# A change to a kernel

A Trainium2 kernel in raw Bass. Each change is traced through the code before it is run; then its result is given, and at the end why.

## The inputs

From the reference program:

~~~python
D_MODEL = 1024
BATCH = 1
SEQ = 256
DEPTH = 1
CTX_LEN = 256
GRID_W = 64
D_CONV = 1024
CONV_W = 3
N_Q_HEADS = 8
N_KV_HEADS = 2
HEAD_DIM = 128
GROUP = N_Q_HEADS // N_KV_HEADS
ROPE_THETA = 10000.0
D_FF = 2816
Q_BLOCK = 128
EPS = 1e-6
N_MOD = 9
Q_W = N_Q_HEADS * HEAD_DIM
KV_W = N_KV_HEADS * HEAD_DIM
PIECE_WIDTHS = (D_CONV, D_CONV, D_CONV, Q_W, KV_W, KV_W, 2 * D_MODEL)
D_IN = int(sum(PIECE_WIDTHS))
SPLITS = tuple(int(s) for s in np.cumsum(PIECE_WIDTHS)[:-1])
DEPTH_2 = 2
CHUNK = 64
A_HEADS = 4
A_WIDTH = D_MODEL
A_HEAD_DIM = A_WIDTH // A_HEADS
CONV_WIDTH = 4
B_HEADS = 8
B_WIDTH = D_MODEL
B_HEAD_DIM = B_WIDTH // B_HEADS
SB_BLOCK = 128
POOL_WINDOWS = (2, 4, 8, 16)
C_GROUPS = len(POOL_WINDOWS)
C_WIDTH = 2 * D_MODEL
C_GROUP_DIM = C_WIDTH // C_GROUPS
N_EVEN = (DEPTH_2 + 1) // 2
N_ODD = DEPTH_2 // 2
EVEN_SPLITS = [A_WIDTH] * 5 + [A_HEADS] * 2 + [B_WIDTH] * 4
EVEN_IN = sum(EVEN_SPLITS)
EVEN_OUT = A_WIDTH + B_WIDTH
ODD_IN = 2 * C_WIDTH
def setup_inputs(seed=0):
    out = dict(first_inputs(seed))
    for name, value in second_inputs(seed + 1).items():
        if name != "x":
            out[name + "_2"] = value
    return out
def setup_inputs(seed=0):
    import zlib
    import numpy as np
    out = dict(_drawn_inputs(seed))
    spreads = {}
    factors = {'q_norm_g': 8.0,
     'k_norm_g': 8.0,
     'post_norm_g_2': 2.909,
     'bias_i_2': 64.0,
     'head_norm_g_2': 4.2}
    for name, (base, spread) in spreads.items():
        noise = np.random.default_rng([zlib.crc32(name.encode()), seed]).standard_normal(out[name].shape)
        drawn = base * np.exp(spread * noise) if base else spread * noise
        out[name] = __import__('jax').numpy.asarray(drawn.astype(out[name].dtype))
    for name, factor in factors.items():
        out[name] = (out[name] * factor).astype(out[name].dtype)
    return out
~~~

## The kernel

This version passes the check below. Parts that the changes do not touch are left out, as marked.

~~~python
from contextlib import ExitStack
from dataclasses import dataclass, field
import numpy as np
import concourse.bass as bass
from concourse import mybir
F32 = mybir.dt.float32
F32R = mybir.dt.float32r
ALU = mybir.AluOpType
ACT = mybir.ActivationFunctionType
AX = mybir.AxisListType.X
D = 1024
T = 256
DFF = 2816
EPS = 1e-6
NEG = -1e30
WR = 6
SR = 4
LOOK = 3
NS = 6
LANES = 3
VEC = {}
_at = 0
for _name, _n in (("n1", 8), ("n2", 8), ("n3", 8), ("fin", 8), ("pre0", 8), ("pre1", 8), ("post0", 8),
# ... lines 24 to 26 left out
    _at += _n
# ... lines 28 to 38 stand in the diff
    def put(name, a):
# ... lines 40 to 44 left out
    perm = np.zeros((128, 128), np.float32)
    perm[swap, p] = 1.0
# ... lines 47 to 51 left out
    sel = np.zeros((128, 4, 128), np.float32)
# ... lines 53 to 58 left out
    col = (t % 64).astype(np.float32)[None, :] * inv[:, None]
    put("cos", np.concatenate([np.cos(row), np.cos(row), np.cos(col), np.cos(col)], 0).astype(np.float32))
    put("sin", np.concatenate([-np.sin(row), np.sin(row), -np.sin(col), np.sin(col)], 0).astype(np.float32))
    cnt = []
    for w in (2, 4, 8, 16):
        cnt += [1.0 / (i + 1) for i in range(w - 1)]
    put("cnt", np.tile(np.array(cnt, np.float32)[None, :], (128, 1)))
    put("eps", np.full((128, 1), EPS, np.float32))
    put("ee", np.full((128, 1), EPS * EPS, np.float32))
    hot = np.zeros((128, 4, 4), np.float32)
# ... lines 69 to 73 left out
class Gemm:
    kind: str
    i: int
    g: int
    w: object
    r0: int
    nk: int
    c0: int
    cols: tuple
    turned: bool
    first: bool
    tiles: list = field(default_factory=list)
# ... lines 86 to 100 left out
class Plan:
    def __init__(self, w):
        self.w = w
        self.seq, self.loads, self.chunks = [], [], []
        self.tile_end, self.tile_free, self.chunk_end = [], [], []
# ... lines 106 to 116 stand in the diff
    def up(self, name, n=1):
        self.count[name] = self.count.get(name, 0) + n
        return name, self.count[name]
    def at(self, name):
        return self.count.get(name, 0)
    def step(self, kind, **kw):
        s = Step(kind, **kw)
        self.seq.append(s)
        return s
    def bank(self, freed):
        b = 4 + self.uses % 3
        self.uses += 1
        before = self.bank_free.get(b)
        self.bank_free[b] = freed
        return b, before
    def load(self, src, nk, freed):
        self.loads.append((src, nk, freed))
        return len(self.loads) - 1
    def tick(self):
        while self.back:
            i = self.turn % min(LANES, len(self.back))
            try:
                next(self.back[i])
                self.turn = i + 1
                return
            except StopIteration:
                self.back.pop(i)
                self.turn = i
    def drain(self):
        while self.back:
# ... lines 147 to 157 stand in the diff
             "v": "ve", "cg": "cge", "vc": "vce", "bg": "bge", "gt": "gte", "mc": "mce", "ga": "gae", "ma": "mae",
             "res": "rse", "eq": "cve", "ek": "cve", "ev": "eve", "eo": "eoe", "ez": "eze", "sq": "sqe", "sk": "ske",
             "sv": "sve", "sz": "sze", "p0": "p0e", "p1": "p1e", "op": "ope", "oz": "oze", "om": "ome"}
    def gemm(self, kind, i, wt, r0, nk, c0, cols, turned=True, g=0, first=False, norm=False):
        n_tiles = 2 if turned else (cols[1] - cols[0]) // 128
        gm = Gemm(kind, i, g, wt, r0, nk, c0, cols, turned, first)
# ... lines 164 to 169 left out
        def run():
            base = len(self.tile_end)
            gm.tiles = list(range(base, base + n_tiles))
            for _ in gm.tiles:
                self.tile_end.append(0)
                self.tile_free.append(self.up(self.EVICT[kind]))
# ... lines 176 to 182 stand in the diff
                        self.marks += 1
                        self.tile_end[t] = self.marks
                else:
                    self.marks += 1
# ... lines 187 to 193 stand in the diff
                    self.step("opp", gemm=gm)
# ... lines 195 to 198 left out
        for _ in range(2 if nk > 8 else 1):
            if self.mods:
                self.mod_part(*self.mods.pop(0))
    def chunk(self, src, m):
        j = len(self.chunks)
# ... lines 204 to 240 stand in the diff
        if pooled:
            self.up("pa", 5)
# ... lines 243 to 279 stand in the diff
            self.gemm("q", i, WIN, 0, 8, 3072 + 256 * i, LAT, first=i == 0)
# ... lines 281 to 298 left out
        self.call(self.drain)
        for i in range(4):
            self.gemm("ma", i, w["w_branch_attn"], 0, 8, 256 * i, (0, T), first=i == 0)
        self.call(self.stats, "s3")
# ... lines 303 to 309 stand in the diff
        self.call(self.norm, 4)
        self.call(lambda: self.back.append(self.final_x()))
        WAB = w["w_in_ab_2"]
        parts = []
        for c in range(2):
            src = WAB[c * 512:c * 512 + 512, 5120:5248].rearrange("(t p) c -> p t c", p=128)
# ... lines 316 to 358 left out
    def norm(self, n, scale=0, row=0):
        if scale:
# ... lines 361 to 367 stand in the diff
        if i == 0:
            self.stats("s6", False)
        self.step("post", a=i)
# ... lines 371 to 391 stand in the diff
                self.call(self.stats, "s2" if n == 1 else "s4")
# ... lines 393 to 400 left out
        todo = None
# ... lines 402 to 483 left out
        for _ in range(5):
# ... lines 485 to 493 left out
        for _ in range(3):
# ... lines 495 to 498 left out
        for _ in range(3):
# ... lines 500 to 505 left out
def build_program(nc, w, out):
# ... lines 507 to 513 stand in the diff
                 "ezt eze sqe ske sve szt sze m1 m1p m1t m2 m2p m3 m3p m4 m4p md1 md2 mhh m5 m5s m5p m5r m6 zh zl "
# ... lines 515 to 521 stand in the diff
        C = sbuf(ctx, "C", [128, NCON])
        X = sbuf(ctx, "X", [128, 8, 512])
# ... lines 524 to 531 stand in the diff
        MOD = sbuf(ctx, "MOD", [128, 72, 2])
# ... lines 533 to 547 stand in the diff
            VV = sbuf(st, "VV", [128, 4, T])
            MC = sbuf(st, "MC", [128, 8, T])
            U = sbuf(st, "U", [128, 2, T + 2])
# ... lines 551 to 558 stand in the diff
            CV = sbuf(st, "CV", [128, 3, T + 3])
# ... lines 560 to 566 stand in the diff
        ES = AC0[:, :, :].rearrange("p a b -> p (a b)")
        def vec(name, i=0, n=1):
            return V[:, VEC[name][0] + i:VEC[name][0] + i + n]
        def con(name, a=0, b=None, rows=128):
            s, e = CON[name]
            return C[0:rows, s + a:(e if b is None else s + b)]
        def mod(i, k, v):
            return MOD[:, 8 * i + k, v:v + 1]
        def parts(j):
            n, m = plan.chunks[j]
            cols = plan.loads[n][0].shape[2]
# ... lines 578 to 580 left out
        NORMED = {1: 0, 2: 16, 3: 32, 4: 40, 5: 48}
# ... lines 582 to 589 stand in the diff
            if s < 2:
# ... lines 591 to 607 stand in the diff
            sp.wait_ge(S["out"], 16 * 8)
        @block.tensor
        def _(pe):
            def ones(name, i):
                sq0, pa0, on0, nb = stat[name]
                n = WIDE[name]
                if name == "s6":
                    slot, parts_ = i % 3, 8
                    pe.wait_ge(S["sq"], sq0 + i + 1)
                else:
                    slot, parts_ = (0, 2, 1)[i], 3
                    if i == 0:
                        pe.wait_ge(S["pa"], pa0 + 5)
                    else:
                        pe.wait_ge(S["sq"], sq0 + 6 + i)
                if i == 0 and nb:
                    pe.wait_ge(S[nb[0]], nb[1])
                pe.matmul(NB[:, 0:n], con("one"), SQ[:, slot, 0:n], start=i == 0, stop=i == parts_ - 1) \
                    .then_inc(S["on"], 1)
            def chunk(s):
# ... lines 628 to 635 left out
                for j, t in enumerate(gm.tiles):
# ... lines 637 to 640 left out
                    for k in range(s.nk):
# ... lines 642 to 666 left out
                        if kk == gm.nk - 1 or (k == s.nk - 1 and j == len(gm.tiles) - 1):
                            mm.then_inc(S["g"], 1)
# ... lines 669 to 673 left out
            for s in seq:
                ps = P[:, s.bank, :]
                if s.free is not None and s.kind not in ("g0", "g1"):
# ... lines 677 to 682 stand in the diff
                        n = s.load + r
                        pe.wait_ge(SW[n % WR], 16 * (n // WR + 1))
                        for k in range(4):
                            kk = 4 * r + k
                            mm = pe.matmul(ps[0:2, 0:256], SC[:, 2 * kk:2 * kk + 2], W[:, n % WR, k, :],
# ... lines 688 to 711 stand in the diff
                        for i in range(6, 8):
# ... lines 713 to 720 left out
                elif s.kind == "qa":
                    for i in range(4):
                        n = 4 * s.a + i
                        pe.wait_ge(S["qs"], n + 1)
# ... lines 725 to 730 stand in the diff
                              rows_of(s.a), start=True, stop=True).then_inc(S["qb"], 1)
                elif s.kind == "rope":
                    ap = head(s.a, s.b)[0]
                    pe.wait_ge(S["qn"], s.c)
                    pe.matmul(ps[:, 0:T], con("perm"), ap, start=True, stop=True).then_inc(S["rm"], 1)
# ... lines 736 to 832 left out
                elif s.kind == "k2":
# ... lines 834 to 836 left out
                    for j, p in enumerate((ps, P[:, s.bank2, :])):
# ... lines 838 to 842 left out
                        pe.matmul(p[:, 128:256], v[:, 1, j * 128:j * 128 + 128], zz[:, T:384], start=False, stop=True) \
# ... lines 844 to 850 stand in the diff
                    pool.wait_ge(S["sq"], sq0 + k + 1)
                    if k > 1:
                        pool.wait_ge(S["pa"], pa0 + k - 1)
                    pool.tensor_tensor(SQ[:, 0, 0:n], SQ[:, 0, 0:n], SQ[:, 1 + (k - 1) % 2, 0:n], ALU.add) \
                        .then_inc(S["pa"], 1)
        @block.scalar
        def _(act):
            own = 0
            def square(name, k, *srcs):
                sq0, pa0, on0, _ = stat[name]
                if name == "s6":
                    slot = k % 3
                    act.wait_ge(S["on"], on0 + max(0, k - 2))
                else:
                    slot = 0 if k == 0 else 1 + (k - 1) % 2
                    if k >= 3:
                        act.wait_ge(S["pa"], pa0 + k - 2)
                    elif on0:
                        act.wait_ge(S["on"], on0)
                    if k == 1 and name == "s3":
                        act.wait_ge(S["qh"], 12)
                    if k == 1 and name == "s5":
                        act.wait_ge(S["m5p"], 4)
                c = 0
                for src, scale in srcs:
                    n = src.shape[1]
                    sq = act.activation(SQ[:, slot, c:c + n], src, ACT.Square, scale=scale)
                    c += n
                sq.then_inc(S["sq"], 1)
# ... lines 880 to 887 left out
            def evict(s):
# ... lines 889 to 893 left out
                for j, t in enumerate(gm.tiles):
# ... lines 895 to 999 left out
                    elif kind == "op":
# ... lines 1001 to 1004 left out
                        act.activation(PV[:, 3 * (c % 2), 16:16 + T], ps, ACT.Copy).then_inc(S["ope"], 1)
                    elif kind == "oz":
                        if g:
                            act.wait_ge(S["ome"], 4 * (g - 1) + k + 1)
                        act.activation(OZ[:, k, :], ps, ACT.Silu).then_inc(S["oze"], 1)
                    elif kind == "om":
                        c = 4 * g + k
                        act.wait_ge(S["ome"], c + 1)
# ... lines 1013 to 1019 stand in the diff
                ps = P[:, s.bank, :]
                if s.kind == "split":
                    n, _ = plan.chunks[s.chunk]
                    a, h, _ = parts(s.chunk)
                    act.wait_ge(SW[n % WR], 16 * (n // WR + 1))
                    if s.chunk >= SR:
                        act.wait_ge(S["g"], plan.chunk_end[s.chunk - SR])
# ... lines 1027 to 1041 stand in the diff
                elif s.kind == "norm":
                    name = HALF[s.a]
                    act.wait_ge(S["on"], stat[name][2] + (8 if name == "s6" else 3))
# ... lines 1045 to 1068 left out
                elif s.kind == "qa":
                    for i in range(4):
                        ap, _, _, (name, v) = head(s.a, i)
                        n = 4 * s.a + i
                        act.wait_ge(S[name], v)
# ... lines 1074 to 1080 stand in the diff
                        .then_inc(S["qr"], 1)
# ... lines 1082 to 1188 left out
        def _(dve):
            own = 0
            def base(n, k, q, cols, scale, r):
                if q >= NS:
                    dve.wait_ge(S["nl"], NORMED[n] + q - NS + 1)
                dve.scalar_tensor_tensor(TS[:, q % NS, 0:T], X[:, k, cols[0]:cols[1]], scale, r, ALU.mult, ALU.mult) \
                    .then_inc(S["nt"], 1)
# ... lines 1196 to 1203 left out
            def evict(s):
# ... lines 1205 to 1208 left out
                for j, t in enumerate(gm.tiles):
# ... lines 1210 to 1249 left out
                    elif kind == "ma":
                        x = X[:, k, 0:T]
                        dve.wait_ge(S["gae"], k + 1)
                        dve.scalar_tensor_tensor(x, x, 1.0, ps, ALU.add, ALU.mult).then_inc(S["mae"], 1)
# ... lines 1254 to 1260 stand in the diff
                        c, ch = 4 * i + 2 * (kind == "ek") + j, (8 if kind == "ek" else 0) + k
                        u, y = CV[:, c % 3, :], TS[:, c % 4, 0:T]
                        dve.wait_ge(S["cve"], c + 1)
                        for m in range(3):
                            if m:
                                dve.wait_ge(S["dv"], own)
# ... lines 1267 to 1291 left out
                        dve.tensor_tensor(y[:, 0:m], cv[:, cur, 16:16 + m], con("cnt", off, off + m), ALU.mult) \
# ... lines 1293 to 1332 left out
            for s in seq:
                ps = P[:, s.bank, :]
                if s.kind == "split":
                    a, h, l = parts(s.chunk)
                    dve.wait_ge(S["wh"], s.chunk + 1)
                    dve.tensor_tensor(l, a, h.bitcast(F32), ALU.subtract).then_inc(S["wl"], 1)
                elif s.kind == "ck":
                    if s.k0 == 0 and s.gemm.first and s.gemm.kind == "q":
                        dve.memset(U[:, :, :], 0.0).then_inc(S["uz"], 1)
                    elif s.k0 == 0 and s.gemm.first and s.gemm.kind == "op" and s.gemm.g == 0:
                        dve.wait_ge(S["g"], end["p0"])
                        dve.memset(PV[:, :, :], 0.0).then_inc(S["pvz"], 1)
# ... lines 1345 to 1422 stand in the diff
                elif s.kind == "norm":
                    if s.a == 4:
                        r2 = RS[:, 0, 256:512]
                        dve.wait_ge(S["tw"], 1)
                        dve.tensor_copy(r2, NB[:, T:2 * T]).then_inc(S["dv"], 1)
                        own += 1
                        dve.tensor_tensor(AM[:, 2, 1, :], vec("fin", 0, 8), vec("pre0", 0, 8), ALU.mult) \
                            .then_inc(S["am"], 1)
# ... lines 1431 to 1491 left out
                    dve.tensor_tensor(tmp, ps[:, 0:T], con("sin"), ALU.mult).then_inc(S["ro"], 1)
                    dve.wait_ge(S["qn"], s.c)
                    dve.tensor_tensor(ap, ap, con("cos"), ALU.mult).then_inc(S["dv"], 1)
# ... lines 1495 to 1531 left out
                        dve.scalar_tensor_tensor(lf, lf, 0.0, t2, ALU.min, ALU.subtract).then_inc(S["dv"], 1)
# ... lines 1533 to 1539 left out
                        dve.tensor_copy(G[:, 4, 128:384], t2).then_inc(S["dv"], 1)
# ... lines 1541 to 1546 left out
                        dve.tensor_scalar(g4, g4, 0.0, -1.0, ALU.max, ALU.mult).then_inc(S["dv"], 1)
# ... lines 1548 to 1564 left out
                    dve.tensor_tensor(wt[:, 0:128], ps[:, 0:128], con("nca"), ALU.add)
                    dve.tensor_tensor(wt[:, 256:384], ps[:, 128:256], con("nca"), ALU.add).then_inc(S["m1t"], 1)
# ... lines 1567 to 1615 left out
                        dve.tensor_copy(zz, p).then_inc(S["dv"], 1)
# ... lines 1617 to 1621 left out
                            dve.tensor_tensor(zz[:, a:a + 128], zz[:, a:a + 128], con("nst"), ALU.add)
                        dve.wait_ge(S["k1"], 2 * n + j + 1)
                        for a in (0, T):
                            td = dve.tensor_tensor(ln[:, a:a + 128], ln[:, a:a + 128], con("m01"), ALU.mult)
# ... lines 1626 to 1680 left out
def kernel(**inputs):
# ... lines 1682 to 1684 left out
    arrays = {}
# ... lines 1686 to 1691 stand in the diff
    arrays["ctxt"] = np.ascontiguousarray(np.asarray(inputs["ctx"])[0].T)
# ... lines 1693 to 1698 left out
~~~

## The check

Each version is built for the chip and then run in the instruction-level simulator with its race detector on. The run must end, and the outputs must be finite and agree with the reference within bounds. A version can fail by a data race, a semaphore race, a deadlock, NaN or inf, wrong values, a read of memory that it has not written, or a refusal by the build. The simulator fills memory that was never written with NaN and refuses most reads of bytes that still belong to an earlier tile. The race detector takes semaphore waits and drains, with what follows from them, as order. Queue order serves between TensorE's matmuls and transposes, except in the row-tile case below; on another engine it does not order a compute instruction's write after an earlier compute instruction's read, whatever the distance. It also counts as data races, when nothing orders them, two engines on one PSUM bank and 32-partition quadrant, reads included; two matmuls from different row tiles of one tiling mode into one bank and quadrant; and two Pool instructions in which different Q7 cores both read or both write the same 16 partitions, the cores being counted from each operand's start partition. A wait on an engine's compute instruction covers its earlier compute instructions. Most reads of SBUF or PSUM bytes last written under another tensor's name are refused, padding included.

## Change 1, to the kernel above

~~~diff
--- before.py
+++ after.py
@@ -28,11 +28,12 @@
 NVEC = _at
 CON = {}
 _at = 0
-for _name, _n in (("id", 128), ("one", 128), ("perm", 128), ("tri", 128), ("m01", 128), ("nst", 128),
-                  ("nca", 128), ("sel", 512), ("cos", 256), ("sin", 256), ("cnt", 26), ("eps", 1), ("ee", 1),
-                  ("hot", 16)):
+for _name, _n in (("id", 128), ("one", 128), ("eps", 1), ("ee", 1), ("hot", 16), ("cnt", 26), ("perm", 128),
+                  ("tri", 128), ("m01", 128), ("nst", 128), ("nca", 128), ("sel", 512), ("cos", 256), ("sin", 256)):
     CON[_name] = (_at, _at + _n)
     _at += _n
+    if _name == "cnt":
+        EARLY = _at
 NCON = _at
 def constants():
     c = np.zeros((128, NCON), np.float32)
@@ -106,11 +107,11 @@
         self.count, self.marks, self.nsplit = {}, 0, 0
         self.bank_free, self.uses = {}, 0
         self.back, self.turn = [], 0
-        self.mods, self.mod_busy, self.mod_done = [], [], set()
-        self.stat, self.nb_free, self.of = {}, None, {}
+        self.mods = []
+        self.stat, self.nb_free = {}, None
         self.end = {}
         self.ready = set()
-        self.prog, self.goal, self.raw_done = [], 0, set()
+        self.prog = []
         self.build()
         for run in self.prog:
             run()
@@ -147,11 +148,8 @@
             self.tick()
     def call(self, fn, *args):
         self.prog.append(lambda: fn(*args))
-    def gone(self, n):
-        return n < 0 or n in self.raw_done or (n in self.of and self.of[n] < self.nsplit)
     def split_to(self, n):
-        self.goal = max(self.goal, min(n, len(self.chunks)))
-        while self.nsplit < self.goal and all(self.gone(i - WR) for i in range(self.chunks[self.nsplit][0] + 1)):
+        while self.nsplit < len(self.chunks) and self.chunks[self.nsplit][0] <= n:
             self.step("split", chunk=self.nsplit)
             self.nsplit += 1
     EVICT = {"fa1": "sil1", "fb1": "hm1", "fx1": "xu1", "fa2": "sil2", "fb2": "hm2", "fx2": "xu2", "q": "qe", "k": "ke",
@@ -176,7 +174,8 @@
             for k0, m, j in parts:
                 while kind == "p0" and first and not {("z", k) for k in range(k0, k0 + m)} <= self.ready:
                     self.tick()
-                self.split_to(j + 1)
+                n = self.chunks[j][0]
+                self.split_to(n + LOOK)
                 last = k0 + m == nk
                 if last:
                     for t in gm.tiles:
@@ -187,7 +186,7 @@
                 self.chunk_end[j] = self.marks
                 self.step("ck", gemm=gm, k0=k0, nk=m, chunk=j, a=int(last))
                 if not (norm and last):
-                    self.split_to(j + LOOK + 2)
+                    self.split_to(n + LOOK + 1)
                 if last and kind in ("eq", "ek"):
                     self.step("cvt", gemm=gm)
                 if last and kind == "op":
@@ -204,37 +203,89 @@
         n = self.load(src, m, [("wh", j + 1), ("wl", j + 1)])
         self.chunks.append((n, m))
         self.chunk_end.append(0)
-        self.of[n] = j
         return j
     def mod_list(self, gs):
         for g in gs:
             for k in range(8):
                 self.mods.append((g, k, 2 if g < 5 else 1))
+    def mod_load(self, g, k):
+        i = (g - 1) * 8 + k
+        src = self.w["w_modt"][i * 128:i * 128 + 128, :].rearrange("p (t c) -> p t c", t=4)
+        return self.load(src, 4, [("md", i + 1)])
     def mod_part(self, g, k, nv):
-        src = self.w["w_mod"][k * 128:k * 128 + 128, g * 1024:g * 1024 + 1024].rearrange("p (t c) -> p t c", c=256)
-        n = self.load(src, 4, [("md", 8 * (g - 2) + k + 1)])
+        n = self.mod_load(g, k)
         def run():
-            if k == 0:
-                while self.mod_busy:
-                    self.tick()
+            self.split_to(n + LOOK)
             self.step("mp", a=g, b=k, c=nv, load=n)
-            self.raw_done.add(n)
-            if k == 7:
-                self.mod_busy.append(g)
-                self.back.insert(0, self.mod_sum(g, nv))
+            self.split_to(n + LOOK + 1)
         self.prog.append(run)
-    def mod_sum(self, g, nv):
-        yield
-        yield
-        self.up("ms")
-        b, f = self.bank(self.up("mo"))
-        self.step("ms", a=g, c=nv, bank=b, free=f)
-        self.mod_busy.remove(g)
-        self.mod_done.add(g)
-    def need(self, *gs):
-        for g in gs:
-            while g not in self.mod_done:
-                self.tick()
+    def pass_over(self, kind, i, wt, nk, c0, cols):
+        gm = Gemm(kind, i, 0, wt, 0, nk, c0, cols, True, kind == "fa1")
+        return gm
+    def part(self, gm, k0, j):
+        if k0 == 0:
+            base = len(self.tile_end)
+            gm.tiles = [base, base + 1]
+            for _ in gm.tiles:
+                self.tile_end.append(0)
+                self.tile_free.append(self.up(self.EVICT[gm.kind]))
+        last = k0 + 4 == gm.nk
+        for t in gm.tiles if last else (0,):
+            self.marks += 1
+            if last:
+                self.tile_end[t] = self.marks
+        self.chunk_end[j] = self.marks
+        self.step("ck", gemm=gm, k0=k0, nk=4, chunk=j, a=int(last))
+    def start(self, scale, shift, fa, fb, chunks):
+        banks = []
+        ga, gb = fa, fb
+        def scales(k):
+            self.step("mp", a=1, b=k, c=2, load=scale[k])
+        def shifts(c):
+            b, f = self.bank(("mv", c + 1))
+            self.step("mm", a=c, load=shift[c], bank=b, free=f)
+            return b
+        def split(i):
+            self.split_to(self.chunks[chunks[i]][0])
+        self.step("cb")
+        for k in range(2):
+            scales(k)
+        self.step("s1", a=0)
+        for k in range(2, 4):
+            scales(k)
+        self.step("s1", a=1)
+        self.step("r1", a=0)
+        self.step("r1", a=1)
+        self.up("sq", 8)
+        self.up("on", 2)
+        self.nb_free = self.up("sr")
+        b = shifts(0)
+        split(0)
+        self.step("mt", a=0, bank=b)
+        self.step("fn", a=0)
+        split(1)
+        b = shifts(1)
+        self.step("mt", a=1, bank=b)
+        self.step("fn", a=1)
+        scales(4)
+        scales(5)
+        self.part(ga, 0, chunks[0])
+        b = shifts(2)
+        self.step("mt", a=2, bank=b)
+        self.step("fn", a=2)
+        self.part(gb, 0, chunks[1])
+        split(2)
+        scales(6)
+        scales(7)
+        b = shifts(3)
+        self.step("mt", a=3, bank=b)
+        self.step("fn", a=3)
+        split(3)
+        self.part(ga, 4, chunks[2])
+        n = self.chunks[chunks[3]][0]
+        self.split_to(n + 1)
+        self.part(gb, 4, chunks[3])
+        self.split_to(n + LOOK)
     def stats(self, name, pooled=True):
         self.stat[name] = (self.at("sq"), self.at("pa"), self.at("on"), self.nb_free)
         self.up("sq", 8)
@@ -243,37 +294,34 @@
         self.up("on", 3 if pooled else 8)
     def build(self):
         w, LAT, ALL = self.w, (256, 512), (0, 512)
-        rows = []
-        def turn():
-            c, g, idx, b = rows.pop(0)
-            self.step("mt", a=c, b=g, c=idx, bank=b)
-        def first(c, g, idx, loads):
-            if c == 3:
-                self.split_to(1 if g else 3)
-            b, f = self.bank(("mv", idx + 1))
-            self.step("mm", a=c, b=g, c=idx, load=loads[0], bank=b, free=f)
-            self.raw_done.update(loads)
-            rows.append((c, g, idx, b))
-            if len(rows) > 1:
-                turn()
-            if c and not g:
-                while rows:
-                    turn()
-                for m in ((), (0,), (1, 2), (3,))[c]:
-                    if m == 0:
-                        self.stats("s1")
-                        self.nb_free = self.up("sr")
-                    self.step("fn", a=m)
-        for c in range(4):
-            for g in (1, 0):
-                loads = []
-                for r in (0, 512):
-                    src = w["w_mod"][r:r + 512, g * 1024 + c * 256:g * 1024 + c * 256 + 256]
-                    loads.append(self.load(src.rearrange("(t p) c -> p t c", p=128), 4, [("mm", len(self.loads) + 1)]))
-                self.call(first, c, g, 2 * c + 1 - g, loads)
+        scale, shift, chunks = {}, {}, []
+        fa = self.pass_over("fa1", 0, w["ffn1_w_in"], 8, 0, ALL)
+        fb = self.pass_over("fb1", 0, w["ffn1_w_in"], 8, DFF, ALL)
+        def shift_load(c):
+            for r in range(2):
+                src = w["w_mod0"][2 * c + r].rearrange("p (t c) -> p t c", t=4)
+                n = self.load(src, 4, [("mm", 2 * c + r + 1)])
+                shift.setdefault(c, n)
+        def weights(gm, k0):
+            src = gm.w[k0 * 128:k0 * 128 + 512, gm.c0:gm.c0 + 256].rearrange("(t p) c -> p t c", p=128)
+            chunks.append(self.chunk(src, 4))
+        for k in range(4):
+            scale[k] = self.mod_load(1, k)
+        shift_load(0)
+        weights(fa, 0)
+        shift_load(1)
+        weights(fb, 0)
+        for k in range(4, 6):
+            scale[k] = self.mod_load(1, k)
+        shift_load(2)
+        for k in range(6, 8):
+            scale[k] = self.mod_load(1, k)
+        shift_load(3)
+        weights(fa, 4)
+        weights(fb, 4)
+        self.call(self.start, scale, shift, fa, fb, chunks)
         self.mod_list([2, 3, 4, 5])
         self.ffn(1, w["ffn1_w_in"], w["ffn1_w_out"], ALL)
-        self.call(self.need, 3, 4)
         self.call(self.norm, 2, 1, 4)
         WIN = w["w_in"]
         for i in range(4):
@@ -303,7 +351,6 @@
         for i in range(4):
             self.gemm("res", i, w["w_out"], 0, 8, 256 * i, (0, T), first=i == 0, norm=i == 3)
         self.call(self.ended, "res")
-        self.call(self.need, 6, 7)
         self.call(self.norm, 3, 2, 7)
         self.mod_list([8])
         self.ffn(2, w["ffn2_w_in"], w["ffn2_w_out"], LAT)
@@ -361,7 +408,6 @@
             self.step("scales", a=scale, b=row)
         self.nb_free = ("two", 1) if n == 4 else self.up("sr")
         self.step("norm", a=n)
-        self.split_to(self.nsplit + LOOK + 1)
     def post(self, i):
         self.ended(f"p{i}")
         self.nb_free = self.up("sr")
@@ -371,21 +417,21 @@
     def gate_rows(self, parts):
         b, f = self.bank(("gfree", 1))
         for c, j in enumerate(parts):
-            self.split_to(j + 1)
+            n = self.chunks[j][0]
+            self.split_to(n + LOOK)
             self.marks += 1
             self.chunk_end[j] = self.marks
             self.step("gr", chunk=j, k0=4 * c, nk=4, bank=b, free=f)
-            self.split_to(j + LOOK + 2)
+            self.split_to(n + LOOK + 1)
         self.ended("gr")
         self.back.append(self.gates(b))
     def ffn(self, n, win, wout, cols):
         a, b = cols
         for f0, f1 in ((0, 12), (12, 22)):
-            for f in range(f0, f1, 2):
+            for f in range(2 if n == 1 and f0 == 0 else f0, f1, 2):
                 self.gemm(f"fa{n}", f, win, 0, 8, f * 128, cols, first=f == 0)
                 self.gemm(f"fb{n}", f, win, 0, 8, DFF + f * 128, cols)
             if f0 == 0:
-                self.call(self.need, 2 if n == 1 else 8)
                 self.call(lambda: self.step("gates", a=n))
             else:
                 self.call(self.ended, "hx", n)
@@ -507,7 +553,7 @@
     with ExitStack() as ctx:
         plan = Plan(w)
         seq, stat, end = plan.seq, plan.stat, plan.end
-        names = ("g wh wl sc mm mr mt mv md ms mo sq pa on sr am gm out sil1 hm1 hh1 hl1 xu1 sil2 hm2 hh2 hl2 xu2 "
+        names = ("g wh wl sc mm mr mt mv md cb sq pa on sr ra ri rb am gm out sil1 hm1 hh1 hl1 xu1 sil2 hm2 hh2 hl2 xu2 "
                  "nt nh nl "
                  "qe ke ve cge vce bge yh yl gte mce gae mae ma2 o2h o2l rse uz yc qs qh qr qi qb qn rm ro rd "
                  "as am1 am2 ae an ap atp at agp oh ol two tw fr fin gr0 gmm gfree gab gq att gz cve cvs cvt cvq eve eoe "
@@ -515,7 +561,7 @@
                  "k1 k1p k1a k1l k1m k2 k2p k2e k3 k3p p0e p1e pst pm ope opc ph pl oze ome rh rl dv pvz")
         S = {n: ctx.enter_context(nc.semaphore(f"s_{n}")) for n in names.split()}
         SW = [ctx.enter_context(nc.semaphore(f"s_w{i}")) for i in range(WR)]
-        SI = [ctx.enter_context(nc.semaphore(f"s_in{i}")) for i in range(4)]
+        SI = [ctx.enter_context(nc.semaphore(f"s_in{i}")) for i in range(7)]
         def sbuf(st, name, shape, dt=F32):
             return st.enter_context(nc.sbuf_tensor(name, shape, dt))
         V = sbuf(ctx, "V", [128, NVEC])
@@ -524,8 +570,10 @@
         W = sbuf(ctx, "W", [128, WR, 4, 256])
         WH = sbuf(ctx, "WH", [128, SR, 4, 256], F32R)
         WL = sbuf(ctx, "WL", [128, SR, 4, 256], F32R)
+        sbuf(ctx, "PAD0", [128, 112])
         XH = sbuf(ctx, "XH", [128, 8, 512], F32R)
         XL = sbuf(ctx, "XL", [128, 8, 512], F32R)
+        sbuf(ctx, "PAD1", [128, 16])
         TS = sbuf(ctx, "TS", [128, NS, 512])
         SQ = sbuf(ctx, "SQ", [128, 3, 512])
         RS = sbuf(ctx, "RS", [128, 2, 512])
@@ -533,15 +581,20 @@
         AM = sbuf(ctx, "AM", [128, 3, 2, 8])
         GM = sbuf(ctx, "GM", [128, 2, 2, 8])
         SC = sbuf(ctx, "SC", [128, 16])
+        RT = AM[:, 2, 1, 0:4]
         AC0 = sbuf(ctx, "AC0", [128, 4, 256])
         P = ctx.enter_context(nc.psum_tensor("P", [128, 8, 512], F32))
         NB = P[:, 7, :]
         GH, GL = {}, {}
         with ExitStack() as st:
+            sbuf(st, "PAD2", [128, 112])
             GH[1], GL[1] = sbuf(st, "GH1", [128, 12, 512], F32R), sbuf(st, "GL1", [128, 12, 512], F32R)
             AC1 = sbuf(st, "AC1", [128, 4, 256])
+            JK = sbuf(st, "JK", [128, 4, 256])
         with ExitStack() as st:
+            sbuf(st, "PAD3", [128, 32])
             YH, YL = sbuf(st, "YH", [128, 8, T], F32R), sbuf(st, "YL", [128, 8, T], F32R)
+            sbuf(st, "PAD4", [128, 64])
             OH, OL = sbuf(st, "OH", [128, 8, T], F32R), sbuf(st, "OL", [128, 8, T], F32R)
             Q = sbuf(st, "Q", [128, 8, T])
             K = sbuf(st, "K", [128, 2, 512])
@@ -551,8 +604,10 @@
             PT = sbuf(st, "PT", [128, 2, 4, T])
             SM = sbuf(st, "SM", [128, 4, 4])
         with ExitStack() as st:
+            sbuf(st, "PAD5", [128, 48])
             GH[2], GL[2] = sbuf(st, "GH2", [128, 12, T], F32R), sbuf(st, "GL2", [128, 12, T], F32R)
         with ExitStack() as st:
+            sbuf(st, "PAD6", [128, 80])
             ZH, ZL = sbuf(st, "ZH", [128, 16, T], F32R), sbuf(st, "ZL", [128, 16, T], F32R)
             G = sbuf(st, "G", [4, 6, 384])
             AT = sbuf(st, "AT", [128, 2, 4])
@@ -560,7 +615,9 @@
             E = {n: sbuf(st, f"E{n}", [128, 2, 2, T]) for n in "qkvoz"}
             EW = sbuf(st, "EW", [128, 2, 384])
         with ExitStack() as st:
+            sbuf(st, "PAD7", [128, 64])
             RH, RL = sbuf(st, "RH", [128, 16, T], F32R), sbuf(st, "RL", [128, 16, T], F32R)
+            sbuf(st, "PAD8", [128, 72])
             PH, PL = sbuf(st, "PH", [128, 2, 4, T], F32R), sbuf(st, "PL", [128, 2, 4, T], F32R)
             OZ = sbuf(st, "OZ", [128, 4, T])
             PV = sbuf(st, "PV", [128, 6, 16 + T])
@@ -582,8 +639,8 @@
         READY = {"fa1": ("nl", 0), "q": ("nl", 16), "fa2": ("nl", 32), "eq": ("nl", 40), "op": ("nl", 48), "mc": ("yl", 0),
                  "ma": ("ol", 0), "res": ("o2l", 0), "p0": ("zl", 0), "p1": ("rl", 0)}
         SUMS = {"fx1": "s2", "fx2": "s4", "res": "s3", "p0": "s5", "p1": "s7"}
-        HALF = {1: "s1", 2: "s2", 3: "s3", 4: "s4", 5: "s6"}
-        WIDE = {"s1": 512, "s2": 512, "s3": T, "s4": 512, "s5": T, "s6": T, "s7": T}
+        HALF = {2: "s2", 3: "s3", 4: "s4", 5: "s6"}
+        WIDE = {"s2": 512, "s3": T, "s4": 512, "s5": T, "s6": T, "s7": T}
         def rows_of(s):
             return MC[0:4, 7, :] if s == 2 else RS[0:4, 1, T * s:T * s + T]
         def head(s, i):
@@ -591,17 +648,25 @@
                 return Q[:, 4 * s + i, :], vec("qg"), True, ("qe", 4 * s + i + 1)
             c = T * (i % 2)
             return K[:, i // 2, c:c + T], vec("kg"), c > 0, ("ke", i // 2 + 1)
+        def squares(v, i):
+            return TS[:, i, :] if v == 0 else SQ[:, i, :] if i < 3 else TS[:, 4, :]
         block = ctx.enter_context(nc.Block())
         @block.sync
         def _(sp):
+            for v, acc in enumerate((AC0, AC1)):
+                sp.dma_start(acc[:, :, :], w["cc"][v:v + 1, :].partition_broadcast(128)
+                             .rearrange("p o (t c) -> p (o t) c", t=4)).then_inc(SI[4 + 2 * v], 16)
             for i, (src, m, _) in enumerate(plan.loads):
                 if i >= WR:
                     for name, v in plan.loads[i - WR][2]:
                         sp.wait_ge(S[name], v)
                 sp.dma_start(W[:, i % WR, 0:m, 0:src.shape[2]], src).then_inc(SW[i % WR], 16)
-                if i == 3:
+                if i == 1:
                     sp.dma_start(X[:, :, 256:512], w["xt"].rearrange("(k p) t -> p k t", p=128)).then_inc(SI[2], 16)
+                if i == 2:
                     sp.dma_start(X[:, :, 0:256], w["ctxt"].rearrange("(k p) t -> p k t", p=128)).then_inc(SI[3], 16)
+                if i == 19:
+                    sp.dma_start(C[:, EARLY:NCON], w["consts"][:, EARLY:NCON]).then_inc(SI[5], 16)
             for k in range(8):
                 sp.wait_ge(S["pst"], 8 + k + 1)
                 sp.dma_start(out[k * 128:k * 128 + 128, :], X[:, k, 256:512]).then_inc(S["out"], 16)
@@ -677,6 +742,20 @@
                     pe.wait_ge(S[s.free[0]], s.free[1])
                 if s.kind == "ck":
                     chunk(s)
+                elif s.kind == "s1":
+                    pe.wait_ge(SI[1], 16)
+                    for i in range(4):
+                        pe.wait_ge(S["sq"], 4 * s.a + i + 1)
+                        for k in range(2):
+                            for t in range(2):
+                                c = 256 * k + 128 * t
+                                mm = pe.matmul(P[:, s.a, t:t + 1], squares(s.a, i)[:, c:c + 128], con("one", 0, 1),
+                                               start=i + k + t == 0, stop=i == 3 and k == 1 and t == 1)
+                    mm.then_inc(S["on"], 1)
+                elif s.kind == "r1":
+                    pe.wait_ge(S["ra"], 3 * s.a + 2)
+                    pe.matmul(NB[:, 0:256] if s.a == 0 else P[:, 2, 0:256], con("one"),
+                              TS[:, 5, 256 * s.a:256 * s.a + 256], start=True, stop=True).then_inc(S["rb"], 1)
                 elif s.kind == "mm":
                     pe.wait_ge(S["sc"], 1)
                     for r in range(2):
@@ -688,24 +767,12 @@
                                            start=kk == 0, stop=kk == 7)
                         mm.then_inc(S["mm"], 1)
                 elif s.kind == "mt":
-                    pe.wait_ge(S["mr"], s.c + 1)
-                    pe.wait_ge(SI[1], 16)
-                    for j in range(2):
-                        mm = pe.matmul(ps[:, 256 + 2 * j:258 + 2 * j], TS[0:2, s.c % NS, 128 * j:128 * j + 128],
-                                       con("id", 0, 2, 2), start=True, stop=True)
+                    pe.wait_ge(S["mr"], s.a + 1)
+                    for j in range(2):
+                        c = 256 * (s.a % 2) + 128 * j
+                        mm = pe.matmul(ps[:, 256 + 2 * j:258 + 2 * j], RS[0:2, 1, c:c + 128], con("id", 0, 2, 2), start=True,
+                                       stop=True)
                     mm.then_inc(S["mt"], 1)
-                elif s.kind == "fn" and s.a == 0:
-                    for i in range(3):
-                        ones("s1", i)
-                elif s.kind == "ms":
-                    pe.wait_ge(S["md"], 8 * (s.a - 1))
-                    for v in range(s.c):
-                        acc = (AC0, AC1)[v]
-                        for j in range(8):
-                            mm = pe.matmul(ps[:, 2 * j + v:2 * j + v + 1],
-                                           acc[:, j // 2, (j % 2) * 128:(j % 2) * 128 + 128], con("one", 0, 1),
-                                           start=True, stop=True)
-                    mm.then_inc(S["ms"], 1)
                 elif s.kind == "norm":
                     name = HALF[s.a]
                     if name == "s6":
@@ -725,6 +792,7 @@
                         pe.matmul(ps[0:4, 0:T], con("hot", 4 * i, 4 * i + 4), SQ[:, 1 + n % 2, 0:T], start=i == 0,
                                   stop=i == 3).then_inc(S["qh"], 1)
                 elif s.kind == "qb":
+                    pe.wait_ge(SI[5], 16)
                     if s.b == 0:
                         pe.wait_ge(S["qi"], s.a + 1)
                     pe.matmul(ps[:, 0:T], con("sel", 128 * s.b, 128 * s.b + 128, 4),
@@ -844,7 +912,7 @@
                             .then_inc(S["k3p"], 1)
         @block.gpsimd
         def _(pool):
-            for name in ("s1", "s2", "s3", "s4", "s5", "s7"):
+            for name in ("s2", "s3", "s4", "s5", "s7"):
                 sq0, pa0, _, _ = stat[name]
                 n = WIDE[name]
                 for k in range(1, 6):
@@ -1013,7 +1081,7 @@
                         act.activation(RH[:, c, :], TS[:, 4 + c // 2 % 2, T * (c % 2):T * (c % 2) + T], ACT.Copy) \
                             .then_inc(S["rh"], 1)
             act.dma_start(V[:, :], w["vecs"]).then_inc(SI[0], 16)
-            act.dma_start(C[:, :], w["consts"]).then_inc(SI[1], 16)
+            act.dma_start(C[:, 0:EARLY], w["consts"][:, 0:EARLY]).then_inc(SI[1], 16)
             act.wait_ge(SI[0], 16)
             act.activation(SC[:, :], vec("c", 0, 16), ACT.Silu).then_inc(S["sc"], 1)
             for s in seq:
@@ -1027,15 +1095,40 @@
                     act.activation(h, a, ACT.Copy).then_inc(S["wh"], 1)
                 elif s.kind == "ck" and s.a:
                     evict(s)
+                elif s.kind == "cb":
+                    for v, acc in enumerate((AC0, AC1)):
+                        act.wait_ge(SI[4 + 2 * v], 16)
+                        act.activation(acc[:, :, :], acc[:, :, :], ACT.Silu).then_inc(S["cb"], 1)
+                elif s.kind == "mm":
+                    act.wait_ge(S["mm"], 2 * s.a + 2)
+                    if s.a >= 2:
+                        act.wait_ge(S["mt"], s.a - 1)
+                    act.activation(RS[0:2, 1, 256 * (s.a % 2):256 * (s.a % 2) + 256], ps[0:2, 0:256], ACT.Copy) \
+                        .then_inc(S["mr"], 1)
+                elif s.kind == "s1":
+                    if s.a == 0:
+                        act.wait_ge(SI[1], 16)
+                        act.activation(RS[:, 1, 0:1], con("eps"), ACT.Sqrt)
+                    act.wait_ge(SI[2 + s.a], 16)
+                    for i in range(4):
+                        act.activation(squares(s.a, i).rearrange("p (k t) -> p k t", k=2),
+                                       X[:, 2 * i:2 * i + 2, 256 - 256 * s.a:512 - 256 * s.a], ACT.Square) \
+                            .then_inc(S["sq"], 1)
+                elif s.kind == "r1":
+                    v = s.a
+                    act.wait_ge(S["on"], v + 1)
+                    act.activation(RT[:, 2 * v:2 * v + 2], P[:, v, 0:2], ACT.Sqrt, scale=1.0 / D, bias=con("eps")) \
+                        .then_inc(S["ra"], 1)
+                    act.wait_ge(S["ri"], v + 1)
+                    for t in range(2):
+                        dg = act.activation(TS[:, 5, 256 * v + 128 * t:256 * v + 128 * t + 128], con("id"), ACT.Copy,
+                                            scale=RT[:, 2 * v + t:2 * v + t + 1])
+                    dg.then_inc(S["ra"], 1)
+                    act.wait_ge(S["rb"], v + 1)
+                    cp = act.activation(RS[:, 0, 256 - 256 * v:512 - 256 * v], NB[:, 0:256] if v == 0 else P[:, 2, 0:256],
+                                        ACT.Copy)
+                    cp.then_inc(S["sr" if v else "ra"], 1)
                 elif s.kind == "fn":
-                    if s.a == 0:
-                        act.wait_ge(SI[2], 16)
-                        act.wait_ge(SI[3], 16)
-                        for k in range(8):
-                            square("s1", k, (X[:, k, :], 1.0))
-                        act.wait_ge(SI[1], 16)
-                        act.wait_ge(S["on"], 3)
-                        act.activation(RS[:, 0, :], NB, ACT.Sqrt, scale=1.0 / D, bias=con("eps")).then_inc(S["sr"], 1)
                     for k in (2 * s.a, 2 * s.a + 1):
                         for v, cols in ((0, (256, 512)), (1, (0, 256))):
                             high(1, k, 2 * k + v, cols, mod(0, k, v))
@@ -1074,7 +1167,7 @@
                         if n >= 2:
                             act.wait_ge(S["qh"], n - 1)
                         else:
-                            act.wait_ge(S["on"], 6)
+                            act.wait_ge(S["on"], stat["s2"][2] + 3)
                         act.activation(SQ[:, 1 + n % 2, 0:T], ap, ACT.Square).then_inc(S["qs"], 1)
                     act.wait_ge(S["qh"], 4 * s.a + 4)
                     act.activation(rows_of(s.a), ps[0:4, 0:T], ACT.Sqrt, scale=1.0 / 128, bias=con("eps", rows=4)) \
@@ -1254,7 +1347,7 @@
                         dve.wait_ge(S["mae"], k + 1)
                         dve.tensor_tensor(x, x, MC[:, k, :], ALU.add).then_inc(S["ma2"], 1)
                     elif kind == "res":
-                        dve.wait_ge(S["mo"], 4)
+                        dve.wait_ge(S["md"], 40)
                         dve.scalar_tensor_tensor(X[:, k, 256:512], ps, mod(5, k, 0), X[:, k, 256:512], ALU.mult,
                                                  ALU.add).then_inc(S["rse"], 1)
                     elif kind in ("eq", "ek"):
@@ -1345,78 +1438,54 @@
                         dve.wait_ge(S["pvz"], 1)
                     if s.a:
                         evict(s)
-                elif s.kind == "mm":
-                    dve.wait_ge(S["mm"], 2 * s.c + 2)
-                    if s.c >= NS:
-                        dve.wait_ge(S["mt"], s.c - NS + 1)
-                    dve.tensor_copy(TS[0:2, s.c % NS, 0:256], ps[0:2, 0:256]).then_inc(S["mr"], 1)
                 elif s.kind == "mt":
-                    c, g = s.a, s.b
-                    dve.wait_ge(S["mt"], s.c + 1)
+                    c = s.a
+                    dve.wait_ge(S["mt"], c + 1)
                     dve.wait_ge(SI[0], 16)
+                    dve.wait_ge(S["md"], 2 * c + 2)
                     for v in range(2):
-                        td = dve.tensor_tensor(MOD[:, 8 * g + 2 * c:8 * g + 2 * c + 2, v], ps[:, 256 + v:256 + v + 3:2],
-                                               vec("bmod", 8 * g + 2 * c, 2), ALU.add)
-                        if g == 1:
-                            td.then_inc(S["dv"], 1)
-                            own += 1
-                    if g == 1:
-                        dve.wait_ge(S["dv"], own)
-                        for v in range(2):
-                            td = dve.scalar_tensor_tensor(AM[:, 0, v, 2 * c:2 * c + 2], MOD[:, 8 + 2 * c:10 + 2 * c, v],
-                                                          1.0, vec("n1", 2 * c, 2), ALU.add, ALU.mult)
+                        dve.tensor_tensor(MOD[:, 2 * c:2 * c + 2, v], ps[:, 256 + v:256 + v + 3:2], vec("bmod", 2 * c, 2),
+                                          ALU.add)
+                        td = dve.scalar_tensor_tensor(AM[:, 0, v, 2 * c:2 * c + 2], MOD[:, 8 + 2 * c:10 + 2 * c, v],
+                                                      1.0, vec("n1", 2 * c, 2), ALU.add, ALU.mult)
                     td.then_inc(S["mv"], 1)
+                elif s.kind == "r1":
+                    v = s.a
+                    dve.wait_ge(S["ra"], 3 * v + 1)
+                    dve.reciprocal(RT[:, 2 * v:2 * v + 2], RT[:, 2 * v:2 * v + 2]).then_inc(S["ri"], 1)
                 elif s.kind == "fn":
-                    if s.a == 0:
-                        dve.wait_ge(SI[2], 16)
-                        dve.wait_ge(SI[3], 16)
-                        dve.wait_ge(S["sr"], 1)
-                        for a in (256, 0):
-                            dve.reciprocal(RS[:, 0, a:a + 256], RS[:, 0, a:a + 256]).then_inc(S["dv"], 1)
-                            own += 1
-                        dve.wait_ge(S["dv"], own)
-                        dve.wait_ge(S["mt"], 4)
                     todo = None
+                    dve.wait_ge(S["mv"], s.a + 1)
                     for k in (2 * s.a, 2 * s.a + 1):
-                        dve.wait_ge(S["mv"], 2 * (k // 2) + 2)
                         for v, cols in ((0, (256, 512)), (1, (0, 256))):
-                            base(1, k, 2 * k + v, cols, AM[:, 0, v, k:k + 1], RS[:, 0, cols[0]:cols[1]])
+                            q = 2 * k + v
+                            dve.wait_ge(S["sr" if v else "ra"], 1 if v else 3)
+                            base(1, k, q, cols, AM[:, 0, v, k:k + 1], RS[:, 0, cols[0]:cols[1]])
                             if todo:
                                 low(1, *todo)
-                            todo = (k, 2 * k + v, cols, mod(0, k, v))
+                            todo = (k, q, cols, mod(0, k, v))
                     low(1, *todo)
                 elif s.kind == "mp":
                     n, g, k = s.load, s.a, s.b
                     dve.wait_ge(SW[n % WR], 16 * (n // WR + 1))
-                    if k == 0:
-                        dve.wait_ge(S["sc"], 1)
-                        if g > 2:
-                            dve.wait_ge(S["ms"], g - 2)
-                    else:
-                        dve.wait_ge(S["md"], 8 * (g - 2) + k)
+                    if s.c == 2 and 8 * (g - 1) + k:
+                        dve.wait_ge(S["md"], 8 * (g - 1) + k)
                     for v in range(s.c):
-                        acc, c = (AC0, AC1)[v], SC[:, 2 * k + v:2 * k + v + 1]
-                        if k == 0:
-                            td = dve.tensor_scalar(acc[:, :, :], W[:, n % WR, :, :], c, None, ALU.mult)
-                        else:
-                            td = dve.scalar_tensor_tensor(acc[:, :, :], W[:, n % WR, :, :], c, acc[:, :, :], ALU.mult,
-                                                          ALU.add)
+                        dve.wait_ge(S["cb"], v + 1)
+                        a = W[:, n % WR, :, :]
+                        col = mod(g, k, v)
+                        td = dve.tensor_tensor_reduce(a if v == s.c - 1 else JK[:, :, :], a, (AC0, AC1)[v][:, :, :], 1.0, vec("bmod", 8 * g + k), ALU.mult,
+                                                      ALU.add, col)
                     td.then_inc(S["md"], 1)
-                elif s.kind == "ms":
-                    g = s.a
-                    dve.wait_ge(S["ms"], g - 1)
-                    for v in range(s.c):
-                        td = dve.tensor_tensor(MOD[:, 8 * g:8 * g + 8, v], ps[:, v:v + 15:2], vec("bmod", 8 * g, 8), ALU.add)
-                    td.then_inc(S["mo"], 1)
                 elif s.kind == "scales":
-                    dve.wait_ge(S["mo"], s.b - 1)
+                    dve.wait_ge(S["md"], 8 * s.b)
                     for v in range(2 if s.a < 2 else 1):
                         dve.scalar_tensor_tensor(AM[:, s.a, v, :], MOD[:, 8 * s.b:8 * s.b + 8, v], 1.0,
                                                  vec("n2" if s.a == 1 else "n3", 0, 8), ALU.add, ALU.mult) \
                             .then_inc(S["am"], 1)
                 elif s.kind == "gates":
                     i = 2 if s.a == 1 else 8
-                    dve.wait_ge(S["mo"], i - 1)
+                    dve.wait_ge(S["md"], 8 * i)
                     for v in range(3 - s.a):
                         td = dve.tensor_scalar(GM[:, s.a - 1, v, :], MOD[:, 8 * i:8 * i + 8, v], 0.5, None, ALU.mult)
                     td.then_inc(S["gm"], 1)
@@ -1686,6 +1755,11 @@
     for name in WEIGHTS:
         a = np.asarray(inputs[name])
         arrays[name] = np.ascontiguousarray(a[0] if a.shape[0] == 1 else a)
+    wm = arrays.pop("w_mod")
+    arrays["w_mod0"] = np.ascontiguousarray(
+        wm[:, 0:1024].reshape(2, 4, 128, 4, 256).transpose(3, 0, 2, 1, 4)).reshape(8, 128, 1024)
+    arrays["w_modt"] = np.ascontiguousarray(wm[:, 1024:].T)
+    arrays["cc"] = np.stack([np.asarray(inputs["c"])[0], np.asarray(inputs["c_ctx"])])
     arrays["vecs"] = vectors(inputs)
     arrays["consts"] = constants()
     arrays["xt"] = np.ascontiguousarray(np.asarray(inputs["x"])[0].T)
~~~

### Trace

1. Hunks, in order.
- CON is reordered; `EARLY` marks the end of `cnt` (300 columns of 1964).
- Plan state: the `gone`, `mod_sum` and `need` machinery goes; `split_to` now counts loads.
- gemm: splits run to `n + LOOK`, then `n + LOOK + 1`.
- `mod_load`, `pass_over`, `part` and `start` are added and `mod_part` is rewritten: steps cb, mp, s1, r1, mm, mt, fn, ck.
- build: loads 0 to 19 are laid out by hand.
- `norm` loses its split; `gate_rows` and `ffn` are adapted.
- Semaphores: `ms mo` out, `cb ra ri rb` in, SI grows to 7.
- SBUF: PADs, `JK`, and `RT` inside AM.
- sync: broadcasts of `cc` into AC0/AC1, and a late constants DMA.
- PE: s1 (banks 0, 1), r1 (banks 7, 2), mt from RS.
- Pool: s1 sums removed.
- ACT: cb, mm, s1, r1. DVE: mt, r1, fn, mp by `tensor_tensor_reduce`.
- kernel(): `w_mod0`, `w_modt`, `cc`.

2. Host layout. `w_modt` row (g-1)*1024 + k*128 + p is output feature g*1024 + k*128 + p of `w_mod`, which is the row base `i * 128` in `mod_load`. `w_mod0` transposes (r, t, p, c, cc) to (c, r, p, t, cc), so entry 2c+r gives `p (t c)`, as the old rearranged load did. Both agree.

3. Constants. Does something read the late part before it lands? The early part holds id, one, eps, ee, hot and cnt. PE waits `SI[5]` at `qb`. The rope matmul follows it on PE, and cos/sin on DVE need `qn`, which depends on `qb`. The printed users are ordered.

4. Ring of six W slots. Loads 0-3 are scales (md 1-4), 4-5 mm, 6 chunk 0, 7-8 mm, 9 chunk 1, 10-11 md 5-6, 12-13 mm, 14-15 md 7-8, 16-17 mm, 18 and 19 chunks 2 and 3. Load 6 waits md 1, load 10 waits mm 1, load 12 waits wh 1/wl 1, load 16 waits md 5, load 18 waits mm 5. `split(2)` needs load 18, hence mm 5 from PE `mm` a=2. That comes after `part(ga, 0)`, which needs fn 0 and fn 1, both earlier on ACT and DVE. No cycle. In steady state a split of load n+4 needs load n-2 freed, which is earlier in the sequence; the fourth chunk ahead waits for a chunk already issued to PE.

5. Counts. The start raises sq by 8 (4+4), on by 2, sr by 1. `ra` reaches 1, 2, 3 for v=0 and 4, 5 for v=1; the waits `3 * v + 1` and `3 * s.a + 2` give 1, 4 and 2, 5. The old constant 6 on `on` becomes `stat["s2"][2] + 3` = 5. Gates a=1 wait md 16: ten gemms before it give 8+10 = 18. Counts agree.

6. PSUM. s1 starts only at `i + k + t == 0`. The Trainium skill's PSUM page says that this clears the bits of the whole bank, so column 1's first matmul overwrites. ACT reads banks 0 and 1 before `ra` 2 and 5, which PE waits for. ACT's read of bank 2 ends with `sr`; `part(gb, 0)` follows `part(ga, 0)`, whose `nl` waits cover the v=1 base that waited for `sr`. In mm/mt, banks 4, 5, 6, 4 are used, the last after `mv` 1. The interleaved ga and gb groups have separate tiles, 0-1 and 2-3; marks run 1, 2, 3-4, 5-6 in PE order.

7. TS, SQ and RS. The dummy Sqrt writes `RS[:, 1, 0:1]` and ACT `mm` a=0 later writes `RS[0:2, 1, 0:256]`. Is that pair ordered? PE waits `sq`, raised after the dummy, and ACT waits `on` before `mm`, so it is. DVE rewrites TS 0-3 after `ra` 3 and TS 4 after `sr`, both later than PE's reads. RT passes ACT, DVE, ACT through `ra` and `ri`. For mt, MOD columns 8+2c and 9+2c are covered by `wait_ge(S["md"], 2 * c + 2)`. These hold.

8. Space. Stack with ZH: 320 + 32768 + 9216 + 32 + 3108 + 20480 + 3072 = 68996 bytes. The common tensors without V add up to 142448. The sum is 211444, leaving about 1,400 bytes below about 212,800 for V and rounding, about 350 columns at most. NVEC is set in lines left out, so the total cannot be closed. The first stack with JK is 57792, well below.

9. Now `mp`, first trip: g=1, k=0, s.c=2, load 0, slot 0. DVE waits SW[0] ≥ 16; the md wait is skipped because `8 * (g - 1) + k` is 0. Trip v=0 waits `cb` ≥ 1, reads `a = W[:, 0, :, :]` and AC0, and writes JK and MOD[:, 8, 0]. It carries no increment. Trip v=1 waits `cb` ≥ 2, reads the same `a` and AC1, and, since `a if v == s.c - 1`, writes its product over `a`.

10. Is the v=1 write to W ordered after the v=0 read of W? Both are DVE instructions. `cb` is raised only by ACT after its Silu over AC0 and AC1, and that depends on nothing DVE does, so it says nothing about v=0 having finished. The only own-engine semaphore is md, raised by v=1 itself. The check does not let the DVE queue order a write after an earlier read. The kernel itself makes `base` wait for `nl` before reusing a TS slot. No wait or drain stands between the two accesses.

11. Could a later trip differ? g=2, k=3: DVE waits md ≥ 11, which covers mp number 11 and its JK write. This mp's v=0 read still comes after that wait, and v=1 waits only `cb` ≥ 2, long satisfied. The same open pair occurs in all 32 mp steps of groups 1 to 4. With s.c=1 there is one instruction and no pair.

12. Other mp accesses. JK written twice in successive steps is ordered by the md wait. The DMA refill of the slot waits md, which covers both instructions. JK and AC1 are overlaid by the next stack only after `scales` waited md 32 and the chain through nt and the matmuls. These close.

13. Weighing. The write-after-read on the W slot between the two `tensor_tensor_reduce` instructions exists on every schedule and appears at the first mp, near the start of the kernel. The values would probably be right, as the second instruction trails the first, but the detector asks for order. A build refusal, through V's unseen size or the pointer scalar in the reduce, stays possible but has no printed line behind it. The forecast is a data race in SBUF on W slot 0.

Verdict before the run: it fails with a data race (chance of passing: 20 in 100).

### Result

The version passed the check. It also gave the right result on a Trainium2 chip.

## Why change 1 passed

A near version deadlocked:

~~~text
DeadlockException: Deadlock detected!
simulate(): machine quiescent with 49 timeline(s) still parked — deadlock:
  core 0 I-11370: parked on SemWait { wait: SyncWait { sync_type: semaphore, id: 110, ant_name: Some("s_sq"), wait_mode: sem_ge_imm, wait_value: Some(18), wait_reg: None }, receive_overhead_ns: 35 }
  core 0 I-11913: parked on SemWait { wait: SyncWait { sync_type: semaphore, id: 112, ant_name: Some("s_on"), wait_mode: sem_ge_imm, wait_value: Some(6), wait_reg: None }, receive_overhead_ns: 8 }
[cut]
~~~

From that version to this one:

~~~diff
--- before.py
+++ after.py
@@ -1168,5 +1168,5 @@
                             act.wait_ge(S["qh"], n - 1)
                         else:
-                            act.wait_ge(S["on"], 6)
+                            act.wait_ge(S["on"], stat["s2"][2] + 3)
                         act.activation(SQ[:, 1 + n % 2, 0:T], ap, ACT.Square).then_inc(S["qs"], 1)
                     act.wait_ge(S["qh"], 4 * s.a + 4)
~~~

The easiest break is the `on` count, which is counted by hand in one place. Before the change, `s1` raised `on` by 3 and `s2` by 3, so ACT's first `qa` square could wait for 6. The change raises it once for each of the two `s1` steps (`self.up("on", 2)`), so the count is 2 + 3 = 5 before `qa`. The wait `stat["s2"][2] + 3` takes base 2 from the plan and gives 5.

The near version kept `act.wait_ge(S["on"], 6)`, and its message shows a park on `s_on` for 6. A sixth increment would come only from `s3`. Pool's first `s3` add waits for `sq0 + k + 1` = 16 + 2 = 18, the other printed park (likely that instruction). ACT makes those squares after `qa`, so the cycle closes. This arithmetic comes from the code and fits the message.

The second place is `mp`: v=0 reads the W slot and v=1 overwrites it; the only wait between them is on `cb`, which says nothing about v=0. The run reported no race there. The check's stated rule would count the pair, and no printed line shows what orders it. A possible explanation lies in the form of the second access: v=1 itself reads the same `a` that v=0 read and writes over it in place. No run isolates this. On the chip the result was right.

The trace in hindsight. Steps 10, 11 and 13 carried the wrong forecast. They correctly saw that `a if v == s.c - 1 else JK[:, :, :]` makes v=1 overwrite what v=0 read and that `cb` does not order the two. Step 10 then said that no wait stands between the two accesses, although step 9 had named the `cb` wait there; that wait does not order them. The steps took it as the likeliest outcome, at 80 in 100, that the detector reports this pair. v=1 itself reads `a` and writes over it in place, so it is not a plain read followed by a plain write; what that form means for the detector was never examined, and step 13 even granted that the values would probably be right. "Exists on every schedule" was stronger than the evidence; the passing run refutes it as a reported fault, without showing the mechanism.

Step 5 is correct: the new total is 5 and the wait is rebased to it. It gave this one clause and did not say that a leftover 6 would deadlock, so the riskiest line was never weighed. The build refusal left possible in step 13 did not occur.

To carry over. When a change alters how often a semaphore is raised, recount every literal wait on it further on, as `on` fell from 6 to 5 here. Treat a same-engine overwrite after a read as a risk to weigh, not a certain report, where the second instruction itself reads exactly the same view and writes over it in place, as v=1 does with `a`.
